# A change to a kernel

A Trainium2 kernel in raw Bass. Each change is traced through the code before it is run; then its result is given, and at the end why.

## The inputs

From the reference program:

~~~python
D_MODEL = 1024
BATCH = 1
SEQ = 256
DEPTH = 2
DEC_BATCH = 8
DEC_SEQ = 8
PAST_LEN = 2048
PAGE_SIZE = 128
N_EVEN = (DEPTH + 1) // 2
N_ODD = DEPTH // 2
RET_HEADS = 4
RET_DK = D_MODEL // 8
RET_DV = D_MODEL // 8
ML_HEADS = 4
ML_DK = D_MODEL // 8
ML_DV = D_MODEL // 8
ML_CONV = 4
HG_HEADS = 8
HG_DK = D_MODEL // 8
HG_DV = D_MODEL // 8
D_FF = 2816
N_EXPERTS = 8
TOP_K = 2
D_FF_EXPERT = 2816
RET_CHUNK = 128
ML_CHUNK = 128
HG_CHUNK = 16
ROPE_BASE = 10000.0
EPS = 1e-6
FORGET_BIAS_LO = 3.0
FORGET_BIAS_HI = 6.0
RET_W = RET_HEADS * RET_DV
ML_W = ML_HEADS * ML_DV
HG_W = HG_HEADS * HG_DV
AB_SPLITS = (RET_HEADS * RET_DK, RET_HEADS * RET_DK, RET_W, RET_W,
             ML_HEADS * ML_DK, ML_HEADS * ML_DK, ML_W, ML_W, ML_HEADS, ML_HEADS)
AB_IN = sum(AB_SPLITS)
C_SPLITS = (HG_HEADS * HG_DK, HG_HEADS * HG_DK, HG_W, HG_W)
C_IN = sum(C_SPLITS)
kernel_name = 'hybrid_retnet_mlstm_hgrn2_moe_step'
~~~

The reference program's inputs, by name, type and shape:

~~~text
x_prompt: float32 [1, 256, 1024]
x_sample: float32 [8, 8, 1024]
state_ret: float32 [1, 8, 4, 128, 128]
state_mlstm_c: float32 [1, 8, 4, 128, 128]
state_mlstm_n: float32 [1, 8, 4, 128]
state_mlstm_m: float32 [1, 8, 4]
state_conv: float32 [1, 8, 3, 1024]
state_hgrn: float32 [1, 8, 8, 128, 128]
ln_mix: float32 [2, 1024]
ln_ffn: float32 [2, 1024]
ln_final: float32 [1024]
w_in_ab: float32 [1, 1024, 4104]
b_gates_ab: float32 [1, 8]
conv_w_ab: float32 [1, 4, 1024]
conv_b_ab: float32 [1, 1024]
ret_gn: float32 [1, 512]
ml_gn: float32 [1, 512]
w_out_ab: float32 [1, 1024, 1024]
w_in_c: float32 [1, 1024, 4096]
hg_lower: float32 [2, 1024]
hg_gn: float32 [1, 1024]
w_out_c: float32 [1, 1024, 1024]
w_ffn_gate: float32 [1, 1024, 2816]
w_ffn_up: float32 [1, 1024, 2816]
w_ffn_down: float32 [1, 2816, 1024]
w_router: float32 [1, 1024, 8]
b_router: float32 [1, 8]
w_moe_gate: float32 [1, 8, 1024, 2816]
w_moe_up: float32 [1, 8, 1024, 2816]
w_moe_down: float32 [1, 8, 2816, 1024]
~~~

## The kernel

This version passes the check below. Parts that the changes do not touch are left out, as marked.

~~~python
import math
from contextlib import ExitStack
import numpy as np
import concourse.bass as bass
from concourse import mybir
F32 = mybir.dt.float32
I32 = mybir.dt.int32
F32R = mybir.dt.float32r
ALU = mybir.AluOpType
ACT = mybir.ActivationFunctionType
AX = mybir.AxisListType
P = 128
D = 1024
KD = D // P
# ... lines 15 to 21 left out
DH = 128
# ... lines 23 to 31 left out
FC = 256
NFC = FF // FC
UNIT = 2048
DSTAGE = 2
DSPLIT = 2
NST = 3
CH = 1024
CHW = [1024, 1024, 768]
NCH = 3
NUNIT = 35
SLOT_OF = [int(s) for s in "01230123012301230123012301230120312"]
STAGE_OF = [int(s) for s in "01234560123456012345601234560123456"]
NSPLIT = 4
NSTAGE = 7
CAP = 128
NBLOCK = 3 * NE
NZERO = 12
BIG = 1024.0
GAMMA = [1.0 - 2.0 ** (-5.0 - h) for h in range(H4)]
GROUP = {"rq": 0, "rk": 1, "rv": 2, "rg": 3, "mq": 4, "mk": 5, "mv": 6, "mo": 7}
AB_STEPS = [(w.rstrip("0123456789"), int("0" + w.lstrip("abcdefghijklmnopqrstuvwxyz_"))) for w in """
    rq gates rk rope0 rope1 columns rv score0 score1 mq0 mq1 along weigh0 mq2 along weigh1 conv0 center0 conv1
    silu0 mq3 along state0 wh wl wh state1 conv2 wl score2 conv3 silu1 mk0 mk1 silu2 wh silu3 score3 weigh2 mk2
    along weigh3 silu4 wl state2 conv4 mv0 conv5 mk3 along state3 conv6 wh silu5 shift4 wh mv1 wl silu6 mv2 mv3
    conv7 center1 silu7 wl mv4 score4 mv5 mo0 weigh4 wh shift5 mo1 along state4 wl score5 wh center2 wl mo2
    finish4 weigh5 finish5 center3 center4 conv_out rg0 along state5 center5 var0 root0 shift6 score6 mo3 weigh6
    mix0 mix1 wh mix2 gate0 wl wh wl rg1 shift7 finish6 score7 mix3 gate1 rg2 along state6 rg3 along weigh7
    center6 finish7 state7 center7 mix4 wh gate2 gate3 n_out mix5 wl
""".split()]
C_GROUP = {"f": 2, "q": 0, "g": 6}
C_STEPS = [(w.rstrip("0123456789"), int("0" + w.lstrip("abcdefghijklmnopqrstuvwxyz_"))) for w in """
    f0 wh wl wh ms f1 forget0 f2 wh f3 ln0 wl forget1 forget2 forget3 q0 q1 wh wl scan0 q2 q3 f4 xa0 da1 f5 xa1
    pa0 wh wl la0 da2 la1 pa1 xa2 wl da3 pa2 xa3 rt f6 la2 f7 wh pa3 da4 da5 xa4 la3 la4 xa5 pa4 forget4 wl da6
    q4 forget5 sig1 pa5 forget6 la5 q5 xa6 la6 wh pa6 forget7 ln1 da7 scan1 xa7 q6 q7 wl la7 pa7 silu1 end0
    xend0 kend0 v0 xb0 v1 pb0 wh db1 wh xb1 wl lb0 turn0 lb1 v2 la8 v3 db2 pb1 v4 wl wh xb2 wl out0 v5 v6 pb2
# ... lines 67 to 74 stand in the diff
for _name, _width in (("ident", P), ("ones", P), ("inv_d", P), ("eps", 1), ("pick", 16), ("center", P),
                      ("cos", NT), ("sin", NT), ("decay", H4 * 320), ("qdec", H4 * SMP), ("kdec", 3 * H4),
                      ("mmask", 192), ("reset", NT), ("minrow", NT), ("level", 7 * P),
                      ("bmask", NB), ("hmask", NB // 2), ("rowbase", 3 * NE), ("tri", P), ("tie", 64), ("slot", CAP)):
    CONST[_name] = (_at, _width)
    _at += _width
NCONST = _at
NFIRST = CONST["pick"][0]
PRM = {}
_at = 0
for _name, _rows in (("ln_mix", 16), ("ln_ffn", 16), ("conv_w", 32), ("conv_b", 8),
                     ("ret_gn", 4), ("ml_gn", 4), ("hg_lower", 16), ("hg_gn", 8)):
    PRM[_name] = _at
    _at += _rows
NPRM = _at
def constants():
    c = np.zeros((P, NCONST), np.float32)
    def put(name, value):
        a, w = CONST[name]
        value = np.asarray(value, np.float64).reshape(len(value), w)
        c[:len(value), a:a + w] = value.astype(np.float32)
    p = np.arange(P)
    put("ident", np.eye(P))
    put("ones", np.ones((P, P)))
    put("inv_d", np.full((P, P), 1.0 / D))
    pick = np.zeros((P, 16))
    pick[:, KD - 1] = 1.0 / DH
    put("pick", pick)
    put("center", np.eye(P) - 1.0 / DH)
    half = DH // 2
    inv = (10000.0 ** (-(np.arange(half, dtype=np.float32) / np.float32(half)).astype(np.float64))).astype(np.float32)
    pos = np.concatenate([np.arange(TP), PAST + np.tile(np.arange(TS), NB)]).astype(np.float32)
    ang = (pos[None, :] * inv[:, None]).astype(np.float32).astype(np.float64)
    put("cos", np.concatenate([np.cos(ang), np.cos(ang)]))
    put("sin", np.concatenate([np.sin(ang), -np.sin(ang)]))
    scale = DH ** -0.5
# ... lines 111 to 116 left out
    for h, g in enumerate(GAMMA):
        decay[:, h, :TP] = np.where(t >= s, g ** np.maximum(t - s, 0), 0) * scale
        decay[:SMP, h, TP:] = np.where(same, g ** np.maximum(t8 - s8, 0), 0) * scale
        qdec[:, h, :] = (g ** (np.arange(SMP) % TS + 1.0))[None, :] * scale
# ... lines 121 to 149 left out
def trunk_kernel(nc, A, O):
    with ExitStack() as ctx:
# ... lines 152 to 154 left out
        def S(name):
            if name not in sems:
                sems[name] = ctx.enter_context(nc.semaphore(name))
            return sems[name]
# ... lines 159 to 164 left out
        AT_RING, AT_HT, AT_ARENA = 0, RING, RING + KD * NT
# ... lines 166 to 209 left out
        HEADS = ((0, 1, 2, 3, 4, 5), (6, 7))
        SQH = {"hn0": [region(NT * u, NT) for u in range(KD)],
               "hn1": [region(5120 + NT * u, NT) for u in range(KD)]}
# ... lines 213 to 216 left out
        OH = region(0, KD, NT)
# ... lines 218 to 228 left out
        HH = parts("h_hi", AT_HT, KD, NT)
        HL_A, HL_C, HL_O = parts("h_lo_a", AT_ARENA + 22064, KD, NT), parts("h_lo_c", AT_ARENA + 15616, KD, NT), \
# ... lines 231 to 241 left out
        WH = [parts(f"w_hi_{i}", at, UNIT) for i, at in enumerate(SLOT_AT)]
        WL = [parts(f"w_lo_{i}", at + UNIT, UNIT) for i, at in enumerate(SLOT_AT)]
# ... lines 244 to 317 left out
        RTOK = sb("RTOK", [P, 3])
# ... lines 319 to 360 left out
        def after_fill(eng, name):
            kind, n = ticket[name]
            eng.wait_ge(filled[kind], n + 1)
        def after_empty(eng, name):
            kind, n = ticket[name]
            eng.wait_ge(emptied[kind], n + 1)
# ... lines 367 to 378 left out
        def _(pe):
            mm = nc.tensor.matmul
            part = {"act": "act", "dve": "dve", "tile": "act"}
            def open_bank(kind, ahead=0):
                kind = part[kind]
# ... lines 384 to 389 left out
            def close_bank(kind, ins, name):
                kind = part[kind]
# ... lines 392 to 508 left out
            def head_variances(tag, g):
                b = open_bank("act")
                for n, u in enumerate(HEADS[g]):
                    if tag == "hn0":
                        after_empty(pe, ("cen", u))
                    else:
                        pe.wait_ge(S("hn1_squares"), u + 1)
                    ins = mm(b[0:KD, 0:NT], C("pick")[:, KD - 1 - n:2 * KD - 1 - n], SQH[tag][u],
                             start=(n == 0), stop=(n == len(HEADS[g]) - 1))
                close_bank("act", ins, (tag, "var", g))
            def head_scale(tag, u):
                g = 0 if u in HEADS[0] else 1
                pe.wait_ge(S(tag + "_scales"), g + 1)
                b = open_bank("dve" if g == 0 else "act")
                ins = mm(b[:, 0:NT], spread_row(HEADS[g].index(u)), rows[:, g, :], start=True, stop=True)
                close_bank("dve" if g == 0 else "act", ins, (tag, "scale", u))
# ... lines 525 to 547 left out
            HA = (HH, HL_A)
# ... lines 549 to 586 left out
            def state_prompt(layer, u):
# ... lines 588 to 597 left out
                close_bank("act", ins, ("sp", layer, u))
# ... lines 599 to 645 left out
            def piece_along(piece):
                if open_tile:
                    tile, after = open_tile.pop()
                    woven(tile, piece)
                    after()
# ... lines 651 to 653 left out
            for n, (name, u) in enumerate(AB_STEPS):
# ... lines 655 to 697 left out
                elif name == "var":
                    head_variances("hn0", u)
# ... lines 700 to 708 left out
            head_variances("hn0", 1)
            def projection_out(kind, src, tag, heads):
# ... lines 711 to 713 left out
                for k in range(KD):
                    if k == HEADS[1][0]:
                        for u in HEADS[1]:
# ... lines 717 to 733 left out
            part.update(act="tail_act", dve="tail_dve")
# ... lines 735 to 763 left out
            HC = (HH, HL_C)
# ... lines 765 to 783 left out
            def level_scores(s, j):
                L = LV[s][j % 2]
                pe.wait_ge(S(f"level_mul{s}"), 8 - j)
                if j == 7:
# ... lines 788 to 790 left out
                    close_bank("dve", ins, ("lv", s, j))
                    return
                for h in range(0, 4, 2):
# ... lines 794 to 799 left out
                    close_bank("dve", ins, ("lv", s, j, h) if h == 0 or j < 3 else ("lv", s, j))
                if j < 3:
# ... lines 802 to 804 left out
                    close_bank("dve", ins, ("lv", s, j))
            part.update(tile="tail_dve")
            for n, (name, u) in enumerate(C_STEPS):
                if name in C_GROUP:
                    key = ("c", C_GROUP[name] + u // 4, u % 4 // 2)
                    tile = tile_parts(need_unit(*key), u % 2 * P, HC, "tile", ("c", name, u), KD,
                                      "n2_h" if (name, u) == ("f", 0) else None)
                    def tile_done(key=key, name=("c", name, u)):
                        if name[2] % 2:
                            used_unit(key, "dve", name)
                    if with_next(C_STEPS, n, ("out",)):
                        open_tile.append((tile, tile_done))
                    else:
                        for _ in tile:
                            pass
                        tile_done()
                elif name == "varc":
                    head_variances("hn1", u)
                elif name == "mixc":
                    head_scale("hn1", u)
                elif name == "ms":
                    add(KD - 2)
                    add(KD - 1)
                elif name == "rt":
                    token_roots("n2")
                elif name == "v":
                    key = ("c", 4 + u // 6, u // 3 % 2)
                    token_block(need_unit(*key), HC, key, ("V", 1, u // 6), u % 3)
                elif name in ("la", "lb"):
                    if u == 0:
                        same_scores("ab".index(name[1]))
                    else:
                        level_scores("ab".index(name[1]), 8 - u)
                elif name == "turn":
                    pe.wait_ge(S("hgrn_kend"), u // 4 + 1)
                    turn_keys(1, u)
                elif name == "out":
                    after_empty(pe, (("V", 1, u // 4), u % 4 // 2, 2))
                    piece_along(outputs(1, u, PH[:, u, :], lambda: after_empty(pe, ("lv", u // 4, 0)), Q[:, u, TP:NT]))
                elif name == "state":
# ... lines 845 to 851 stand in the diff
            for k in range(KD):
                if k == 4:
                    add(KD - 2)
                    add(KD - 1)
                pe.wait_ge(S("n3_value"), k + 1)
                ins = mm(b[0:NE, 0:NT], wrt[:, k, :], U_R[:, k, :], start=(k == 0), stop=(k == KD - 1))
                if k < CREDIT:
                    ins.then_inc(S("unit_used"), 1)
            close_bank("dve", ins, "logit_rows")
            token_roots("n3")
            pe.wait_ge(S("logits_ready"), 1)
            b = open_bank("dve")
            for i, (t0, tn) in enumerate(BLK):
                ins = nc.tensor.transpose(b[0:tn, i * NE:(i + 1) * NE], LGT[:, t0:t0 + tn], ident[0:NE, 0:NE])
            close_bank("dve", ins, "logits")
            for i, (t0, tn) in enumerate(BLK):
                for g in range(2):
                    b = open_bank("act")
                    for k in range(4):
                        ins = nc.tensor.transpose(b[0:tn, k * P:(k + 1) * P], U_R[:, 4 * g + k, t0:t0 + tn], ident)
                    close_bank("act", ins, ("hn", i, g))
            pe.wait_ge(S("chosen"), 1)
            b = open_bank("dve")
            for i, (t0, tn) in enumerate(BLK):
                for j in range(i):
                    mm(b[0:tn, i * NE:(i + 1) * NE], ones[:, 0:tn], SELM[:, j, :], start=(j == 0), stop=False)
                mm(b[0:tn, i * NE:(i + 1) * NE], C("tri")[0:tn, 0:tn], SELM[0:tn, i, :], start=(i == 0), stop=True)
            for i, (t0, tn) in enumerate(BLK):
                ins = mm(b[:, 3 * NE:4 * NE], ones[0:tn, :], SELM[0:tn, i, :], start=(i == 0), stop=(i == 2))
            close_bank("dve", ins, "ranks")
            after_empty(pe, "ranks")
            after_empty(pe, ("hn", 2, 1))
            def spread():
                for g in range(2):
                    for m in range(4):
# ... lines 887 to 908 left out
            def expert_round(it, last):
                def gate_or_up(kind, c, q):
# ... lines 911 to 918 left out
                    wh, wl = [w[SLOT_OF[p]][:, 0:unit_size(p)].rearrange("p (k n) -> p k n", n=CHW[c]) for w in (WH, WL)]
                    for j in range(2):
                        k = 2 * q + j
                        for g, at in bank_columns(c):
                            out = banks[(0 if kind == "g" else 2) + g][:, 0:at.stop - at.start]
                            ins = product3(out, (XGH[:, k, :], XGL[:, k, :]), (wh[:, j, at], wl[:, j, at]),
# ... lines 925 to 932 left out
                def down(c, r):
# ... lines 934 to 939 left out
                    wh, wl = [w[SLOT_OF[p]][:, :].rearrange("p (j n) -> p j n", n=D) for w in (WH, WL)]
                    for j in range(2):
                        ff = slice(AT_AT[c] + (2 * r + j) * P, AT_AT[c] + (2 * r + j + 1) * P)
                        for g in range(2):
                            at = slice(g * 512, (g + 1) * 512)
                            ins = product3(banks[4 + g][:, :], (ATH[:, ff], ATL[:, ff]), (wh[:, j, at], wl[:, j, at]),
# ... lines 946 to 977 left out
        def _(sp):
            x_p = A["x_prompt"][0].rearrange("(i p) d -> p i d", p=P)
            x_s = A["x_sample"].rearrange("b t d -> (b t) d")
            sp.dma_start(XN[:, 0:2, :], x_p).then_inc(S("x_in"), 16)
            sp.dma_start(XN[0:SMP, 2, :], x_s).then_inc(S("x_in"), 16)
            def load_dense(n):
                if n >= DSTAGE:
                    sp.wait_ge(S("dense_split"), n - DSTAGE + 1)
# ... lines 986 to 988 left out
                if key == "ffn":
                    at = slice(c * FC + half * P, c * FC + half * P + P)
                    sp.dma_start(v[:, :, 0:P], w_fg[:, :, at]).then_inc(sem, 16)
                    sp.dma_start(v[:, :, P:2 * P], w_fu[:, :, at]).then_inc(sem, 16)
                elif key == "fd":
                    src = w_fd[:, half * (FT // 2):(half + 1) * (FT // 2), c * P:(c + 1) * P]
                    sp.dma_start(v[:, 0:5, :], src[:, 0:5, :]).then_inc(sem, 16)
                    sp.dma_start(v[:, 5:11, :], src[:, 5:11, :]).then_inc(sem, 16)
                elif key == "ab" and c in WIDE:
                    for k in range(4 * half, 4 * half + 4, 2):
                        src = w_ab[:, k:k + 2, c * 512:(c + 1) * 512]
                        sp.dma_start(v[:, k - 4 * half:k - 4 * half + 2, :], src).then_inc(sem, 16)
                else:
                    at = slice(c * 512 + half * 256, c * 512 + (half + 1) * 256)
                    src = {"ab": w_ab, "oab": w_oab, "c": w_c, "oc": w_oc}[key][:, :, at]
                    sp.dma_start(v[:, 0:4, :], src[:, 0:4, :]).then_inc(sem, 16)
                    sp.dma_start(v[:, 4:8, :], src[:, 4:8, :]).then_inc(sem, 16)
            for n in range(NDENSE):
                load_dense(n)
                piece = n - place[("ffn", 2, 0)]
                if 0 <= piece < NZERO:
                    sp.wait_ge(S("zero"), 1)
                    flat = XD[CAP:(NBLOCK + 1) * CAP, :].rearrange("(p b) (r d) -> p (b r) d", p=P, d=256)
                    size = 4 * NBLOCK // NZERO
                    sp.dma_start(flat[:, piece * size:(piece + 1) * size, :], ZERO[:, :].unsqueeze(1).to_broadcast(
# ... lines 1014 to 1017 left out
            def load_unit(e, p):
# ... lines 1019 to 1021 left out
                if kind == "d":
                    v = stage.rearrange("p (j n) -> p j n", n=D)
                    for j in range(2):
                        k = c * CH // P + 2 * q + j
                        src = wd[:, bass.ds(e, 1), k:k + 1, :].rearrange("p o k n -> p (o k) n")
                        sp.dma_start(v[:, j:j + 1, :], src).then_inc(sem, 16)
                else:
                    n = CHW[c]
                    v = stage[:, 0:2 * n].rearrange("p (k n) -> p k n", n=n)
                    for j in range(2):
# ... lines 1032 to 1034 left out
                        sp.dma_start(v[:, j:j + 1, :], src).then_inc(sem, 16)
            def load_expert(e, done):
                for p in range(NU):
                    before = p - distance(STAGE_OF, p)
                    if done is not None:
                        sp.wait_ge(S("unit_split"), done + (before + 1))
                    elif before >= 0:
                        sp.wait_ge(S("unit_split"), before + 1)
                    load_unit(e, p)
            for i in range(NST):
                sp.wait_ge(S(f"state_out_{i}"), 16 * len(range(i, KD, NST)) * 2)
            after_fill(sp, ("oc", KD - 1))
            load_expert(0, None)
            sp.wait_ge(S("rounds_known"), 1)
            rounds = sp.value_load(NIT[0:1, 0:1], min_val=NE, max_val=3 * NE)
            final = sp.value_load(NIT[0:1, 1:2], min_val=NE - 1, max_val=3 * NE - 1)
            sp.wait_ge(S("rows_sent"), 16 * 6)
            with sp.Fori(1, rounds) as it:
                e = it & (NE - 1)
                sp.compute_val(e)
                sp.wait_ge(S("xg_full"), it * 2)
                sp.dma_start(XS, XDN[:, bass.ds(it, 1), :].rearrange("p o d -> p (o d)")).then_inc(S("xs_in"), 16)
                load_expert(e, it * NU)
            sp.wait_ge(S("rows_written"), rounds * 16 + 16 * NZERO)
            sp.dma_start(FETCH[:, 0:2], XD[0:P, 0:2]).then_inc(S("second_written"), 16)
            sp.wait_ge(S("xg_full"), rounds * 2)
            sp.wait_ge(S("unit_split"), final * NU + turn_of[("d", 1, 3)])
            gain = A["ln_final"].rearrange("(o d) -> o d", o=1).to_broadcast([P, D])
            sp.dma_start(GAIN, gain).then_inc(S("gain_in"), 16)
            y_p = O["y_prompt"][0].rearrange("(i p) d -> p i d", p=P)
            y_s = O["y_sample"].rearrange("b t d -> (b t) d")
            for i in range(3):
                sp.wait_ge(S("y_rows"), i + 1)
                if i < 2:
                    sp.dma_start(y_p[:, i:i + 1, :], YN[:, i:i + 1, :]).then_inc(S("y_out"), 16)
                else:
                    sp.dma_start(y_s, YN[0:SMP, 2, :]).then_inc(S("y_out"), 16)
            sp.wait_ge(S("y_out"), 48)
        @block.scalar
        def _(act):
# ... lines 1075 to 1080 left out
            def take(name):
                after_fill(act, name)
# ... lines 1083 to 1100 left out
            def split_dense():
# ... lines 1102 to 1107 left out
                fn(unit_flat(n, DWH), unit_flat(n, DST), ACT.Copy).then_inc(S("dense_hi"), 1)
            def high_of(tag, src, k, hi):
                act.wait_ge(S(tag + "_value"), k + 1)
                fn(hi[:, k, :], src[:, k, :], ACT.Copy).then_inc(S(tag + "_hi"), 1)
            def high(tag, src):
                for k in range(KD):
                    high_of(tag, src, k, HH)
# ... lines 1115 to 1131 left out
            fn(RS[:, :], RS[:, :], ACT.Sqrt, scale=1.0 / D, bias=C("eps")).then_inc(S("token_roots"), 1)
            free(fn(prm[:, :], take("prm")[:, 0:NPRM], ACT.Copy))
# ... lines 1134 to 1137 left out
            fn(CARRY.rearrange("p k n -> p (k n)"), b[:, 0:192], ACT.Copy)
            free(fn(NS0, b[:, 192:224], ACT.Copy))
            split_dense()
            act.wait_ge(S("wgate_in"), 16)
            fn(WGH[:, :, :], wgate[:, :, :], ACT.Copy).then_inc(S("wgate_hi"), 1)
# ... lines 1143 to 1149 left out
            def conv_in(k):
# ... lines 1151 to 1155 left out
                fn(seqs[:, :, 0:3], CARRY[:, k, :].rearrange("p (b j) -> p b j", j=3), ACT.Copy)
                b = take(("ab", 4 + k // 4, k % 4))
                fn(row[:, 3:SX], b[:, 0:TP], ACT.Copy)
                free(fn(seqs[:, :, 3:3 + TS], b[:, TP:NT].rearrange("p (b t) -> p b t", t=TS), ACT.Copy))
            def gate_rows():
# ... lines 1161 to 1165 left out
                n = step(fn(L_R, T_R, ACT.Exp, scale=-1.0))
                act.wait_ge(act_step, n)
                fn(L_R, L_R, ACT.Ln, bias=1.0).then_inc(S("gate_ln"), 1)
                act.wait_ge(S("gate_exps_in"), 1)
                fn(wprow[0:H4, :], wprow[0:H4, :], ACT.Exp).then_inc(S("gate_exps"), 1)
                fn(WE_R, WE_R, ACT.Exp).then_inc(S("gate_exps"), 1)
            def columns():
                b = take("cols")
                for i, (t0, tn) in enumerate(BLK):
                    ins = fn(SRC[0:tn, i].rearrange("p r h -> p (r h)"), b[0:tn, 8 * i:8 * i + 8], ACT.Copy)
                free(ins)
            def conv_rows():
                for g in range(2):
                    free(fn(CO[:, g * 512:(g + 1) * 512], take(("conv_out", g))[0:27, :], ACT.Copy))
                after_empty(act, ("conv_out", 1))
                act.dma_start(O["conv_p"][0, 0], CO[0:3, :]).then_inc(S("stores"), 16)
                act.dma_start(O["conv_s"][0].rearrange("b j c -> (b j) c"), CO[3:27, :]).then_inc(S("stores"), 16)
            def keys(layer, u, scale):
                b = take(("kn", layer, u))
                for i, (t0, tn) in enumerate(BLK):
                    dst, src = KN[0:tn, u % 2, i, :], b[0:tn, i * P:(i + 1) * P]
                    ins = fn(dst, src, ACT.Copy) if scale is None else fn(dst, src, ACT.Copy, scale=scale(i, tn))
                free(ins)
            def prompt_state(layer, u):
                b = take(("sp", layer, u))
                if u + 8 * layer >= 2:
                    act.wait_ge(S(f"sp_stored_{u % 2}"), 16 * ((u + 8 * layer) // 2))
                ins = fn(SPO[:, u % 2, :], b[:, 0:DH], ACT.Copy)
                if layer == 0 and u >= H4:
                    ins = fn(NRAW[:, u - H4, :], b[:, DH:DH + 9], ACT.Copy)
                free(ins)
                out = O["hg_p"] if layer else O["ret_p"] if u < H4 else O["mc_p"]
                after_empty(act, ("sp", layer, u))
                act.dma_start(out[0, 0, u if layer else u % H4], SPO[:, u % 2, :]).then_inc(S(f"sp_stored_{u % 2}"), 16)
            kdec = C("kdec").rearrange("p (i h) -> p i h", h=H4)
# ... lines 1201 to 1211 stand in the diff
                free(fn(SQH["hn0"][u], b[:, 0:NT], ACT.Square))
            def shift(u):
                b = take(("em", u))
                if u >= H4 + 2:
                    after_empty(act, ("den", u - 2))
                free(fn(EM[:, u % 2, :], b[:, 0:NT], ACT.Exp, scale=-1.0))
                after_empty(act, ("bc", u))
                h = u - H4
                fn(WB[:, 0:TP], WB[:, 0:TP], ACT.Exp, bias=SRC[:, 0, 0, h:h + 1])
                fn(WB[:, TP:384], WB[:, TP:384], ACT.Exp, bias=SRC[:, 1, 0, h:h + 1])
                fn(WB[0:SMP, 384:448], WB[0:SMP, 384:448], ACT.Exp,
                   bias=SRC[0:SMP, 2, 0, h:h + 1]).then_inc(S("w_exp"), 1)
            for name, u in AB_STEPS:
                if name in ("rq", "rk"):
                    split_dense()
                    for h in range(4):
                        if h == 3:
                            split_dense()
                        free(fn((Q, K)[GROUP[name]][:, h, :], take(("ab", GROUP[name], h))[:, 0:NT], ACT.Copy))
                elif name == "rv":
                    split_dense()
                    split_dense()
                elif name in ("mq", "mk", "mo", "rg"):
                    if name in ("mq", "mk"):
                        conv_in(4 * (GROUP[name] - 4) + u)
                    elif name == "mo":
                        free(fn(G[:, H4 + u, :], take(("ab", 7, u))[:, 0:NT], ACT.Sigmoid))
                    else:
                        free(fn(G[:, u, :], take(("ab", 3, u))[:, 0:NT], ACT.Silu))
                elif name == "wh":
                    split_dense()
                elif name == "gates":
                    gate_rows()
                elif name == "columns":
                    columns()
# ... lines 1247 to 1250 left out
                elif name == "score":
                    if u >= 2:
                        after_fill(act, ("ss", 0, u - 2, 1))
# ... lines 1254 to 1265 left out
                elif name == "n_out":
                    free(fn(NTO[:, :], take("n_out")[0:36, 0:P], ACT.Copy))
# ... lines 1268 to 1282 left out
            after_fill(act, ("ab", 3, 3))
            mixed("hn0", "mix0", OR, lambda u: act.wait_ge(S("gated0"), u + 1) if u < H4 else
                  after_empty(act, ("hn0", "scale", u)))
# ... lines 1286 to 1289 left out
            for f in range(FT + 1):
                if f > 0:
                    after_empty(act, ("fu", f - 1))
                    fn(FTH[:, f - 1, :], SG[:, (f - 1) % NSG, :], ACT.Copy).then_inc(S("ff_hi"), 1)
# ... lines 1294 to 1297 left out
            for k in range(KD):
# ... lines 1299 to 1301 left out
                high_of("n2", U_C, k, HH)
# ... lines 1303 to 1308 left out
            for name, u in C_STEPS:
# ... lines 1310 to 1314 left out
                        fn(Q[:, u, :], Q[:, u, :], ACT.Silu).then_inc(S("q_silu"), 1)
                elif name == "rt":
                    b = take(("n2", "rt"))
                    fn(RTOK[:, 0:2], b[:, 0:2], ACT.Copy)
                    free(fn(RTOK[0:SMP, 2:3], b[0:SMP, 2:3], ACT.Copy))
                elif name == "wh":
                    split_dense()
                elif name == "sig":
                    after_empty(act, ("c", "f", 7))
                    fn(K[:, 4:8, :], K[:, 4:8, :], ACT.Sigmoid).then_inc(S("f_sigmoid"), 1)
                elif name == "ln":
                    act.wait_ge(S("hgrn_k"), 4 * u + 4)
                    fn(LV[u][1][:, :, :], LV[u][1][:, :, :], ACT.Ln).then_inc(S("forget_ln"), 1)
                elif name == "silu":
                    after_empty(act, ("c", "q", 7))
                    fn(Q[:, 4:8, :], Q[:, 4:8, :], ACT.Silu).then_inc(S("q_silu"), 1)
                elif name == "silug":
                    after_empty(act, ("c", "g", 4 * u + 3))
                    at = slice(4 * u, 4 * u + 4)
                    fn(GC[:, at, :], GC[:, at, :], ACT.Silu).then_inc(S("g_silu"), 1)
                elif name in ("xa", "xb"):
                    level_exps("ab".index(name[1]), 7 - u)
                elif name == "xend":
                    act.wait_ge(S("end_diff"), u + 1)
                    at = slice(4 * u, 4 * u + 4)
                    fn(LV[u][1][:, :, :], LV[u][1][:, :, :], ACT.Exp).then_inc(S("end_exp"), 1)
                    fn(ES[:, at, :], CUM[:, at, TP:NT], ACT.Exp).then_inc(S("end_exp"), 1)
                elif name == "turn":
                    if u >= 2:
                        after_fill(act, ("ss", 1, u - 2, 1))
                    keys(1, u, None)
                elif name == "out":
                    free(fn(OH[:, u, :], take(("num", 1, u))[:, 0:NT], ACT.Copy))
                elif name == "sq":
                    after_empty(act, ("num", 1, u))
# ... lines 1350 to 1355 stand in the diff
            mixed("hn1", "mix1", OH, lambda u: after_empty(act, ("hn1", "scale", u)))
            projected_out("oc", "n3")
            root("n3")
            b = take(("n3", "rt"))
            fn(RTOK[:, 0:2], b[:, 0:2], ACT.Copy)
            free(fn(RTOK[0:SMP, 2:3], b[0:SMP, 2:3], ACT.Copy))
            after_empty(act, ("n3", "rt"))
            for i, (t0, tn) in enumerate(BLK):
                for g in range(2):
                    free(fn(HN[0:tn, i, g * 512:(g + 1) * 512], take(("hn", i, g))[0:tn, :], ACT.Copy,
                            scale=RTOK[0:tn, i:i + 1]))
            act.wait_ge(S("router_diff"), 1)
            fn(GATE[:, :, :], GATE[:, :, :], ACT.Exp).then_inc(S("router_exp"), 1)
            def split_high(done, p, k):
                s = STAGE_OF[p]
                act.wait_ge(stage_landed[s], k * (32 * stage_uses[s]) + 32 * (STAGE_OF[:p].count(s) + 1))
                act.wait_ge(S("unit_used"), done + (p - distance(SLOT_OF, p) + 1 + CREDIT))
                fn(WH[SLOT_OF[p]][:, 0:unit_size(p)], STAGE[:, s, 0:unit_size(p)], ACT.Copy).then_inc(S("unit_hi"), 1)
            def tokens_high(k, g, first):
                act.wait_ge(S("xg_full"), k + g + 1)
                hi = XGH[:, 4 * g:4 * g + 4, :].rearrange("p k n -> p (k n)")
                fn(hi, banks[first + g][:, :], ACT.Copy).then_inc(S("xg_high"), 1)
            split_high(0, 0, 0)
            split_high(0, 1, 0)
            tokens_high(0, 0, 2)
            split_high(0, 2, 0)
            tokens_high(0, 1, 2)
            for p in range(3, NSPLIT):
                split_high(0, p, 0)
            act.wait_ge(S("rounds_known"), 1)
            rounds = act.value_load(NIT[0:1, 0:1], min_val=NE, max_val=3 * NE)
            final = act.value_load(NIT[0:1, 1:2], min_val=NE - 1, max_val=3 * NE - 1)
            def expert_round(it, last):
                def silu(c):
                    act.wait_ge(S("unit_used"), it * NU + CREDIT + gate_last[c] + 1)
# ... lines 1391 to 1397 left out
                def turned(c):
                    act.wait_ge(S("t_full"), it * NCH + c + 1)
                    for g, at in bank_columns(c):
                        ins = fn(ATH[:, AT_AT[c] + at.start:AT_AT[c] + at.stop], banks[6 + g][:, 0:at.stop - at.start], ACT.Copy)
                    ins.then_inc(S("at_hi"), 1)
                for p in range(NU):
# ... lines 1404 to 1410 left out
                    if p == NU - 1 and last:
# ... lines 1412 to 1414 left out
                        fn(YS[:, 0:512], banks[4][:, :], ACT.Copy).then_inc(S("last_rows"), 1)
                    elif p == NU - 1:
                        act.wait_ge(S("unit_used"), it * NU + CREDIT + NU)
                        act.wait_ge(S("rows_written"), it * 16 + 16 * (NZERO + 1))
                        for g in range(2):
                            ins = fn(YS[:, g * 512:(g + 1) * 512], banks[4 + g][:, :], ACT.Copy)
# ... lines 1421 to 1434 left out
            for i, (t0, tn) in enumerate(BLK):
# ... lines 1436 to 1438 left out
                fn(SS[0:tn, i:i + 1], SS[0:tn, i:i + 1], ACT.Sqrt, scale=1.0 / D, bias=C("eps", tn)).then_inc(
# ... lines 1440 to 1444 left out
        def _(dve):
# ... lines 1446 to 1452 left out
            def take(name):
                after_fill(dve, name)
                kind, n = ticket[name]
                assert kind in ("dve", "tail_dve") or "scale" in name
# ... lines 1457 to 1475 left out
            def low(tag, k, src, lo, hi=HH):
                dve.wait_ge(S(tag + "_hi"), k + 1)
                v.tensor_tensor(lo[:, k, :], src[:, k, :], hi[:, k, :].bitcast(F32), ALU.subtract).then_inc(
                    S(tag + "_h"), 1)
# ... lines 1480 to 1499 left out
            scale = take("n0_scale")
            for k in range(KD + 1):
                if k < KD:
                    ins = v.scalar_tensor_tensor(out=OR[:, k, :], in0=xT[:, k, :], scalar=prow("ln_mix", k),
                                                 in1=scale[:, 0:NT], op0=ALU.mult, op1=ALU.mult)
# ... lines 1505 to 1507 left out
                if k > 0:
                    low("n0", k - 1, OR, HL_A)
# ... lines 1510 to 1561 left out
            def new_states(layer, u, scale):
                slot = ST[:, u % NST]
                dve.wait_ge(S(f"state_in_{layer}_{u % NST}"), 16 * (u // NST + 1))
                for g in range(2):
                    b = take(("ss", layer, u, g))
                    for s in range(4):
                        q = 4 * g + s
                        ins = v.scalar_tensor_tensor(out=slot[:, q, :], in0=slot[:, q, :], scalar=scale(q),
# ... lines 1570 to 1624 left out
            def scaled_head(src, tag, u):
                b = take((tag, "scale", u))
# ... lines 1627 to 1631 left out
            def mlstm_state(u):
                new_states(0, u, lambda q: MDEC[:, u % 2, q:q + 1])
                after_empty(dve, ("sp", 0, u))
# ... lines 1635 to 1640 left out
            for name, u in AB_STEPS:
# ... lines 1642 to 1654 left out
                elif name == "wl":
                    split_dense()
                elif name == "mv":
                    half, i = u // 3, u % 3
                    tn, at = BLK[i][1], 512 + 256 * half
                    free(v.tensor_copy(V[0:tn, i, at:at + 256], take((("V", 0, 1), half, i))[0:tn, 0:256]))
                elif name == "gates":
                    gate_rows()
                elif name == "rope":
                    rope(u)
                elif name == "conv":
                    conv(u)
                elif name == "shift":
                    shift(u)
                elif name == "score":
                    if u >= 2:
                        after_fill(dve, ("num" if u < H4 + 2 else "den", *((0,) if u < H4 + 2 else ()), u - 2))
                    if u < H4:
                        ret_score(u)
                    else:
                        mlstm_score(u)
                elif name == "weigh":
                    weighed(u)
                elif name == "finish":
                    finish(u)
                elif name == "state":
                    if u < H4:
                        new_states(0, u, lambda q: GAMMA[u] ** TS)
                    else:
                        mlstm_state(u)
                elif name == "root":
                    head_reciprocals("hn0", u)
                elif name == "mix":
                    after_empty(dve, ("cen", u))
                    scaled_head(OR, "hn0", u)
                elif name == "gate":
                    after_empty(dve, ("hn0", "scale", u))
                    after_empty(dve, ("ab", 3, u))
# ... lines 1693 to 1699 stand in the diff
                        if tag == "hn1":
                            dve.wait_ge(S("gated1"), u + 1)
                        else:
                            after_empty(dve, ("cen", u))
                        scaled_head(src, tag, u)
                    low(out, u, src, lo)
            def projected_out(kind, tag, row, dst, lo=None, hi=None):
                for k in range(KD):
                    add_to_x((kind, k), k)
                    after_empty(dve, (kind, k))
                    gained(tag, row, k, dst)
                    if k > 0 and lo is not None:
                        low(tag, k - 1, dst, lo, hi)
                    if k % 2:
                        split_dense()
                if lo is not None:
                    low(tag, KD - 1, dst, lo, hi)
                scale_of(tag)
            bound = prm[:, PRM["hg_lower"]:PRM["hg_lower"] + 16].rearrange("p (a b) -> p a b", b=8)
            step(v.tensor_tensor(LBT[:, 2, :], bound[:, 0, :], bound[:, 1, :], ALU.max))
            v.tensor_tensor(LBT[:, 0, :], bound[:, 0, :], LBT[:, 2, :], ALU.subtract)
            v.tensor_tensor(LBT[:, 1, :], bound[:, 1, :], LBT[:, 2, :], ALU.subtract).then_inc(S("lb_max"), 1)
            mix(OR, "hn0", "mix0", HL_A)
            dve.wait_ge(S("lb_exp"), 1)
            step(v.tensor_tensor(LBT[:, 2, :], LBT[:, 0, :], LBT[:, 1, :], ALU.add))
            step(v.reciprocal(LBT[:, 2, :], LBT[:, 2, :]))
            step(v.tensor_tensor(LB, LBT[:, 1, :], LBT[:, 2, :], ALU.mult))
            step(v.tensor_scalar(OMLB, LB, -1.0, 1.0, ALU.mult, ALU.add))
            dve.wait_ge(S("stores"), 16 * 6)
            projected_out("oab", "n1", 0, U_F, HL_F, HH_F)
            for f in range(FT + 1):
                if f < FT:
                    b = take(("fg", f))
                    free(v.tensor_tensor(SG[:, f % NSG, :], b[:, 0:NT], rsq[:, :], ALU.mult))
                if f == FT // 2:
                    v.memset(PH[SMP:P, :, 384:448], 0.0)
                    for i in range(NST):
                        dve.wait_ge(S(f"state_out_{i}"), 16 * len(range(i, KD, NST)))
                if f > 0:
                    dve.wait_ge(S("ff_hi"), f)
# ... lines 1740 to 1746 left out
            for k in range(KD):
# ... lines 1748 to 1754 left out
                if k > 0:
                    low("n2", k - 1, U_C, HL_C)
                split_dense()
            low("n2", KD - 1, U_C, HL_C)
# ... lines 1759 to 1779 left out
            def level_scores(s, j):
                if j == 7:
                    b = take(("lv", s, j))
                    free(v.tensor_copy(PH[:, 4 * s:4 * s + 4, P:TP], b[:, :].rearrange("p (h n) -> p h n", n=P)))
                    return
                after_empty(dve, ("lv", s, j + 1) if j < 6 else ("diag", s, "s"))
                mask = level[:, j, :].bitcast(mybir.dt.uint32).unsqueeze(1).to_broadcast([P, 2, P])
                for h in range(0, 4, 2):
                    b = take(("lv", s, j, h) if h == 0 or j < 3 else ("lv", s, j))
# ... lines 1789 to 1792 left out
                if j < 3:
                    b = take(("lv", s, j))
# ... lines 1795 to 1809 left out
            for name, u in C_STEPS:
                if name in C_GROUP:
                    b = take(("c", name, u))
                    if name == "g" and u < 4:
                        after_fill(dve, ("lv", 0, 0))
                    dst = {"f": K, "q": Q, "g": GC}[name]
                    free(v.tensor_tensor(dst[:, u, :], b[:, 0:NT], rsq[:, :], ALU.mult))
                elif name == "wl":
# ... lines 1818 to 1831 left out
                        ins = v.tensor_tensor_scan(CUM[:, 4 * u + h, :], C("reset"), LV[u][1][:, h, :], 0.0, ALU.mult, ALU.add)
                    step(ins)
                    level_differences(u, 7)
                elif name in ("pa", "pb"):
                    s = "ab".index(name[1])
                    dve.wait_ge(S("q_silu"), 4 + s)
                    level_products(s, 7 - u)
                elif name in ("da", "db"):
                    s = "ab".index(name[1])
                    if u > 1:
                        after_fill(dve, ("lv", s, 9 - u))
                    level_differences(s, 7 - u)
                elif name in ("la", "lb"):
                    s = "ab".index(name[1])
                    if u == 0:
                        same_scores(s)
                    else:
                        level_scores(s, 8 - u)
                elif name == "end":
                    at = slice(4 * u, 4 * u + 4)
                    end = LV[u][1]
                    after_fill(dve, ("lv", u, 1))
                    v.tensor_tensor(end[:, :, 0:TP], CUM[:, at, TP - 1:TP].to_broadcast([P, 4, TP]), CUM[:, at, 0:TP],
                                    ALU.subtract)
                    cs = CUM[:, at, TP:NT].rearrange("p h (b t) -> p h b t", t=TS)
                    v.tensor_tensor(end[:, :, TP:NT].rearrange("p h (b t) -> p h b t", t=TS),
                                    cs[:, :, :, TS - 1:TS].to_broadcast([P, 4, NB, TS]), cs,
                                    ALU.subtract).then_inc(S("end_diff"), 1)
                elif name == "kend":
                    at = slice(4 * u, 4 * u + 4)
                    dve.wait_ge(S("end_exp"), 2 * u + 2)
                    v.tensor_tensor(K[:, at, :], K[:, at, :], LV[u][1][:, :, :], ALU.mult).then_inc(S("hgrn_kend"), 1)
                    v.tensor_tensor(Q[:, at, TP:NT], Q[:, at, TP:NT], ES[:, at, :], ALU.mult).then_inc(S("qe1"), 1)
                elif name == "state":
                    dec = ES[:, u, :].rearrange("p (b t) -> p b t", t=TS)[:, :, TS - 1]
# ... lines 1867 to 1872 stand in the diff
                elif name == "gate":
                    dve.wait_ge(S("hn1_squares"), u + 1)
                    dve.wait_ge(S("g_silu"), u // 4 + 1)
                    v.scalar_tensor_tensor(out=OH[:, u, :], in0=OH[:, u, :], scalar=prow("hg_gn", u), in1=GC[:, u, :],
                                           op0=ALU.mult, op1=ALU.mult).then_inc(S("gated1"), 1)
            after_fill(dve, ("lv", 1, 0))
            mix(OH, "hn1", "mix1", HL_O)
            v.memset(HN[SMP:P, 2, :], 0.0)
            v.memset(ONE[SMP:P, 2, :], 0.0)
            projected_out("oc", "n3", 8, U_R)
            b = take("logit_rows")
            dve.wait_ge(S("router_in"), 32)
            free(v.tensor_tensor(LGT, b[0:NE, 0:NT], rsq[0:NE, :], ALU.mult))
            after_empty(dve, "logit_rows")
            v.tensor_scalar(LGT, LGT, brt[:, 0:1], None, ALU.add).then_inc(S("logits_ready"), 1)
            step(v.memset(LG[:, :, :], 0.0))
            b = take("logits")
            v.tensor_copy(LG[:, 0:2, :], b[:, 0:16].rearrange("p (i e) -> p i e", e=NE))
            free(v.tensor_copy(LG[0:SMP, 2, :], b[0:SMP, 16:24]))
            after_empty(dve, "logits")
            c1 = CMP[:, :, :].rearrange("p i (e f) -> p (i e) f", f=NE)
            c2 = CM2[:, :, :].rearrange("p i (e f) -> p (i e) f", f=NE)
            for i in range(3):
                other = LG[:, i, :].unsqueeze(1).to_broadcast([P, NE, NE])
                me = LG[:, i, :].unsqueeze(2).to_broadcast([P, NE, NE])
                v.tensor_tensor(c1[:, i * NE:(i + 1) * NE, :], other, me, ALU.is_gt)
                v.tensor_tensor(c2[:, i * NE:(i + 1) * NE, :], other, me, ALU.is_equal)
            v.reduce_max(V1[:, :], LG[:, :, :], AX.X)
            step(v.memset(RND[:, :], 0.0))
            step(v.tensor_tensor(CM2[:, :, :], CM2[:, :, :], C("tie").unsqueeze(1).to_broadcast([P, 3, 64]), ALU.mult))
            step(v.tensor_tensor(CMP[:, :, :], CMP[:, :, :], CM2[:, :, :], ALU.add))
            step(v.tensor_reduce(SELM[:, :, :].rearrange("p i e -> p (i e)"), c1, AX.X, ALU.add))
            v.tensor_scalar(SELM[:, :, :], SELM[:, :, :], 1.5, None, ALU.is_lt).then_inc(S("chosen"), 1)
            v.tensor_tensor(GATE[:, :, :], LG[:, :, :], V1[:, :].unsqueeze(2).to_broadcast([P, 3, NE]),
                            ALU.subtract).then_inc(S("router_diff"), 1)
# ... lines 1908 to 2039 left out
        def _(pool):
# ... lines 2041 to 2058 left out
            def spread(layer, u):
                if u >= 1:
                    after_fill(pool, ("ss", layer, u - 1, 1))
# ... lines 2062 to 2100 left out
            after_fill(pool, ("fd", KD - 1))
# ... lines 2102 to 2154 left out
~~~

## The check

Each version is built for the chip and then run in the instruction-level simulator with its race detector on. The run must end, and the outputs must be finite and agree with the reference within bounds. A version can fail by a data race, a semaphore race, a deadlock, NaN or inf, wrong values, a read of memory that it has not written, or a refusal by the build. The simulator fills memory that was never written with NaN and refuses most reads of bytes that still belong to an earlier tile.

## Change 1, to the kernel above

~~~diff
--- before.py
+++ after.py
@@ -67,8 +67,8 @@
     lb2 db3 state0 turn1 v7 xb3 lb3 sq0 v8 wh pb3 out1 wl v9 turn2 db4 out2 sq1 db5 xb4 lb4 state1 v10 state2
     pb4 db6 xb5 g0 lb5 turn3 sq2 xb6 wh v11 pb5 out3 wh wl pb6 sq3 lb6 wl g1 db7 xb7 g2 pb7 g3 lb7 end1 state3
     xend1 wh g4 lb8 kend1 g5 wh wl turn4 turn5 silug0 out4 wl sq4 gate0 out5 sq5 varc0 rootc0 state4 g6 gate1
-    gate2 mixc0 g7 gate3 state5 turn6 turn7 out6 mixc1 mixc2 mixc3 out7 state6 wl sq6 gate4 gate5 mixc4 sq7
-    gate6 mixc5 wh silug1 gate7 state7
+    gate2 mixc0 g7 gate3 state5 silug1 turn6 turn7 out6 mixc1 mixc2 mixc3 sq6 out7 state6 part0 part1 wl gate4
+    gate5 mixc4 sq7 mixc5 part2 part3 varc1 gate6 gate7 rootc1 wh part4 part5 state7
 """.split()]
 CONST = {}
 _at = 0
@@ -845,7 +845,6 @@
                     after_empty(pe, (("V", 1, u // 4), u % 4 // 2, 2))
                     state_prompt(1, u)
                     piece_along(state_samples(1, u))
-            head_variances("hn1", 1)
             add = projection_out("oc", (HH, HL_O), "n3", "hn1")
             pe.wait_ge(S("router_in"), 32)
             b = open_bank("dve")
@@ -1201,11 +1200,13 @@
             def head_roots(tag, g):
                 free(fn(HS[:, g, :], take((tag, "var", g))[0:KD, 0:NT], ACT.Sqrt, bias=C("eps", KD)))
             def mixed(tag, out, src, after):
-                for u in range(KD):
+                for u in (HEADS[1] if tag == "hn1" else range(KD)):
                     if u == 2:
                         head_roots(tag, 1)
-                    after(u)
-                    fn(HH[:, u, :], src[:, u, :], ACT.Copy).then_inc(S(out + "_hi"), 1)
+                    part_high(out, u, src, after)
+            def part_high(out, u, src, after):
+                after(u)
+                fn(HH[:, u, :], src[:, u, :], ACT.Copy).then_inc(S(out + "_hi"), 1)
             def centered(u):
                 b = take(("cen", u))
                 fn(OR[:, u, :], b[:, 0:NT], ACT.Copy)
@@ -1350,6 +1351,9 @@
                     fn(SQH["hn1"][u], OH[:, u, :], ACT.Square).then_inc(S("hn1_squares"), 1)
                 elif name == "rootc":
                     head_roots("hn1", u)
+                elif name == "part":
+                    after_fill(act, ("c", "g", 7))
+                    part_high("mix1", u, OH, lambda u: after_empty(act, ("hn1", "scale", u)))
                 elif name == "state":
                     prompt_state(1, u)
             after_fill(act, ("c", "g", 7))
@@ -1693,7 +1697,7 @@
                     v.scalar_tensor_tensor(out=OR[:, u, :], in0=OR[:, u, :], scalar=prow("ret_gn", u), in1=G[:, u, :],
                                            op0=ALU.mult, op1=ALU.mult).then_inc(S("gated0"), 1)
             def mix(src, tag, out, lo):
-                for u in range(KD):
+                for u in (HEADS[1] if tag == "hn1" else range(KD)):
                     if u == 2:
                         head_reciprocals(tag, 1)
                     if u in HEADS[1]:
@@ -1867,6 +1871,9 @@
                     new_states(1, u, lambda q: dec[:, q:q + 1])
                 elif name == "rootc":
                     head_reciprocals("hn1", u)
+                elif name == "part":
+                    after_fill(dve, ("lv", 1, 0))
+                    low("mix1", u, OH, HL_O)
                 elif name == "mixc":
                     dve.wait_ge(S("gated1"), u + 1)
                     scaled_head(OH, "hn1", u)
~~~

### Trace

1. The diff, hunk by hunk.
   - The tail of `C_STEPS`: `silug1` moves up to just after `state5`. `sq6` moves before `out7`. `part0` to `part5`, `varc1` and `rootc1` are new. `state7` stays last, now after `varc1` and `rootc1`.
   - PE: `head_variances("hn1", 1)` after the loop is removed; `varc1` stands for it.
   - Scalar, `mixed`: hn1 runs only `HEADS[1]`, that is 6 and 7, so `head_roots` at `u == 2` goes; `part_high` is new (OH to HH, `mix1_hi`).
   - Scalar, loop: `part` waits for the fill of ("c","g",7) and then calls `part_high`.
   - Vector, `mix`: the same narrowing; `head_reciprocals` at `u == 2` goes.
   - Vector, loop: `part` waits for the fill of ("lv",1,0) and calls `low("mix1", u, OH, HL_O)`.

2. Step counts. The old tail has `wl`, `wh` once each after `state6`; the new one has `wl` and `wh` once each too, in that order. So `split_dense` is called as often as before on both engines. `sq6`, `sq7`, `out7`, `gate4` to `gate7`, `mixc4`, `mixc5`, `state6` and `state7` each remain once.

3. Does `mix1_hi` count rightly? Scalar increments it for u = 0, 1 (value 2), then 2, 3 (4), 4, 5 (6), then 6, 7 in `mixed` (8). `low` waits `k + 1`: 1 for u = 0, 4 for u = 3, 8 for u = 7. One engine increments it in index order, so every wait has one meaning.

4. Can `part` overwrite HH while a C tile still reads it? HC is `(HH, HL_C)`; the last readers are `g7` and, earlier, `v11`. Scalar waits for the fill of `g7`, which PE signals after its matmuls, and TensorE matmuls complete in program order by the Trainium skill's TensorE page. HH is free. For HL_O the same wait on ("lv",1,0) stands before the parts; its address lies in left-out lines, so overlap with other arena data cannot be settled here.

5. Is OH final when a part reads it? `part_high` waits for `("hn1","scale",u)` to be emptied, which the Vector engine's `scaled_head` does. `mixc0` to `mixc3` stand before `part0`, `mixc4` and `mixc5` before `part4`. Each producer precedes the part in the list, so there is neither a stale read nor a cycle there.

6. Deadlock around `silug1`. Scalar now waits for the emptying of `g7` before `turn6`. Could PE hold `g7` open in `open_tile` until `out6`? `state5` calls `piece_along`, which pops an open tile, weaves it and runs `after()`. `state5` precedes `turn6` on PE, so `g7` closes without needing Scalar's turn. Vector takes `g7` at its own step. That closes it.
   `varc1` on PE needs `hn1_squares` of 7 and 8, from `sq6` and `sq7`. Scalar reaches `sq7` after `part1`, which needs only `mixc1`. `rootc1` on Vector awaits Scalar's `rootc1`. No cycle appears.

7. Bank tickets of kind "act", renamed "tail_act" by `part.update`. The `sp`, `var` and group 1 `scale` banks all pass through `open_bank("act")`. Old PE order at the end: sp6, sp7, var1, scale6, scale7. New PE order: sp6 (`state6`), var1 (`varc1`), sp7 (`state7`), scale6, scale7. With sp6 as ticket n these are n, n+1, n+2, n+3, n+4. Scalar consumes sp6, var1, sp7 in that same order, so its own frees match the tickets.

8. scale6 and scale7 differ: `head_scale` uses `"dve" if g == 0 else "act"`, and Vector takes them; its assertion says `kind in ("dve", "tail_dve") or "scale" in name`. The other engines test this release with `after_empty`, which waits on `emptied[kind]` at n + 1. So `emptied["tail_act"]` gets increments from two engines, Scalar for sp7 and Vector for scale6. What orders them?

9. In the old order the chain is complete: Scalar frees sp7, then frees var1 in `head_roots`, whose result Vector's `head_reciprocals` needs; its `hn1_scales` opens `head_scale`; only then does Vector free scale6. Every Scalar free precedes.

10. In the new order var1's free happens at `rootc1`, before `part4`, `part5` and `state7` on Scalar. Vector needs for scale6: `rootc1`, `part5` (`mix1_hi` at 6), its own `state7` (`ss` banks from PE), `gated1` at 7, and scale6 filled by PE. PE needs for scale6: `hn1_scales` at 2 and a free bank. None of these requires Scalar's `state7`. Scalar may linger there: `prompt_state` for u = 7, layer 1 waits `sp_stored_1` at 16 * (15 // 2) = 112, a DMA's completion, before copying sp7.

11. Could the bank wait in `open_bank` order it? Its lines are left out. With one tail_act bank, scale6 would wait for the emptying of sp7. With two or more, ticket n+3 waits at most for var1 (n+1) or sooner. `turn6` followed directly by `turn7`, and six `("hn", i, g)` transposes in a row, suggest a ring of several banks, but its size is not printed.

12. The waits affected. `after_empty(act, ("sp", 1, 7))` asks for `emptied["tail_act"]` at n + 3. Its intended third increment is Scalar's free of sp7, but Vector's free of scale6 also raises the count from n + 2 to n + 3. The SPO store is then issued on a count that either increment can give. `after_empty(act, ("hn1","scale",6))` at n + 4 may likewise take one release for the other. No other wait on Vector, in `new_states` or `mix`, refers to sp7: the printed lines of `new_states` take only `ss` and `state_in`.

13. Does `part5` help? It is on Scalar before `state7`, so Vector's wait for it orders only work up to `part5`. Does `gated1` help? Vector raises it itself. The data of OH 6 and 7 come from `out6` and `out7`, also earlier. The suspicion stays open.

14. Weighing: counts, HH, OH and the cycle checks close. What remains is moving `state7` behind the hn1 group 1 root, which takes away the order between Scalar's release of sp7 and Vector's release of scale6 on one shared semaphore. It holds on any schedule with more than one tail_act bank, and a detector of semaphore races would meet it before any wrong value. The forecast is a semaphore race; the unprinted ring depth, and an unseen order inside the left-out lines, are the main doubts.

Verdict before the run: it fails with a semaphore race (chance of passing: 27 in 100).

### Result

The version failed with a semaphore race.

~~~text
SemaphoreRace: DVE (I-10209) increments semaphore 115:emptied_by_tail_act from 31 to 32 and is not ordered after Activation (I-8157)'s wait for it >= 31, which can be met by Activation (I-8155) (incremented it to 31) and also by this update: on hardware the wait may pass after either.
~~~

## Trying a fix

Steps 10 and 12 found it: Activation's I-8155 frees sp7 (31), I-8157 is `after_empty(act, ("sp", 1, 7))`, and DVE's 32 likely frees scale6. `state7` must precede `varc1` and `rootc1`; moving only `rootc1` would break PE's bank order.

~~~diff
--- before.py
+++ after.py
@@ -69,5 +69,5 @@
     xend1 wh g4 lb8 kend1 g5 wh wl turn4 turn5 silug0 out4 wl sq4 gate0 out5 sq5 varc0 rootc0 state4 g6 gate1
     gate2 mixc0 g7 gate3 state5 silug1 turn6 turn7 out6 mixc1 mixc2 mixc3 sq6 out7 state6 part0 part1 wl gate4
-    gate5 mixc4 sq7 mixc5 part2 part3 varc1 gate6 gate7 rootc1 wh part4 part5 state7
+    gate5 mixc4 sq7 mixc5 part2 part3 state7 varc1 gate6 gate7 rootc1 wh part4 part5
 """.split()]
 CONST = {}
~~~

Scalar now frees sp7 and passes its wait before it frees var1; Vector's root, `hn1_scales` and the scale6 release all come later. The tickets return to sp6, sp7, var1, scale6, scale7. `state7` stays behind `mixc5`, so the `ss` banks keep their place, and no `wh` or `wl` moves. The remaining risk is a fault hidden so far, such as HL_O overlapping arena data still in use when the early parts write; it weighs less than the closed order. Chance of passing: 77 in 100.

The patched version passed the check.

The run confirms that moving `state7` closes the race; nothing was run on a chip. The patch cures the fault but gives up an overlap: `part4`, `part5` and the group 1 root again follow sp7's store wait. "must precede" is too strong: a Vector wait for sp7's release before scale6's would also do. "break PE's bank order" is inexact: PE's order would stay, and Scalar would free sp7 and wait at it before freeing var1, out of ticket order.

## Why change 1 failed

An increment that a wait for at least a count did not count is safe when it is ordered after the wait, or after the increments that the wait counted. Vector's release of scale6 was ordered neither after Scalar's wait for 31 nor after Scalar's release of sp7, which that wait counted. Before the change Scalar's release of sp7 preceded that of var1, on which scale6 depended.

A run on a chip could store wrong data: the store could start on SPO before the copy lands, since the Trainium skill's DMA page says that a semaphore wait happens on the issuing sequencer before dispatch (not run).

The trace in hindsight. The forecast was right, by the right cause. Step 12 decided it. Its last example is wrong: `after_empty(act, ("hn1", "scale", 6))` at n + 4 cannot pass without scale6's free, because Vector frees scale6 before scale7 and the Scalar frees alone reach only n + 3. Step 6 is false in "`part1`, which needs only `mixc1`": it also waits on `after_fill(act, ("c", "g", 7))`; the no-cycle finding stands, as `g7` stands before `part1` in `C_STEPS`. Step 11 rested on left-out lines and a guess at the ring depth; the result settles that PE's bank wait does not order scale6 behind sp7. Step 4's HL_O overlap stayed open on unprinted addresses; the patched version keeps the parts and passes, so the simulator saw no fault there.

To carry over. When more than one engine increments a semaphore, check for each wait that every increment it is not meant to count is ordered after the wait or after the increments that it counts. It is not enough that each engine's own increments are in ticket order.
